# A change to a kernel

A Trainium2 kernel in raw Bass. Each change is traced through the code before it is run; then its result is given, and at the end why.

## The inputs

From the reference program:

~~~python
D_MODEL = 1024
BATCH = 1
SEQ = 256
DEPTH = 2
DEC_BATCH = 8
DEC_SEQ = 8
PAST_LEN = 1024
PAGE_SIZE = 128
N_META = 16
N_HEADS = 16
N_KV_HEADS = 2
HEAD_DIM = D_MODEL // N_HEADS
GROUP = N_HEADS // N_KV_HEADS
ATT_W = N_HEADS * HEAD_DIM
KV_W = N_KV_HEADS * HEAD_DIM
WINDOW = 128
BLOCK = 128
ATT_SCALE = HEAD_DIM ** -0.5
REC_W = 5 * D_MODEL // 4
REC_BLOCKS = 16
REC_BW = REC_W // REC_BLOCKS
CONV_W = 4
LRU_C = 8.0
D_FF = 3 * D_MODEL
N_EXPERTS = 8
TOP_K = 2
EXPERT_FF = 3 * D_MODEL // 2
N_DENSE = (DEPTH + 1) // 2
N_MOE = DEPTH // 2
IN_SIZES = (ATT_W, KV_W, KV_W, REC_W, REC_W, D_MODEL, D_MODEL)
IN_W = sum(IN_SIZES)
RMS_EPS = 1e-6
kernel_name = 'hybrid_swa_sink_rglru_moe_step'
~~~

The reference program's inputs, by name, type and shape:

~~~text
x_prompt: float32 [1, 256, 1024]
x_sample: float32 [8, 8, 1024]
cache_k: float32 [2, 8, 128, 2, 64]
cache_v: float32 [2, 8, 128, 2, 64]
state_conv: float32 [2, 8, 3, 1280]
state_rglru: float32 [2, 8, 1280]
meta_tokens: float32 [16, 1024]
ln_mix: float32 [2, 1024]
w_in: float32 [2, 1024, 5888]
attn_sinks: float32 [2, 16]
w_conv: float32 [2, 4, 1280]
b_conv: float32 [2, 1280]
w_rg_a: float32 [2, 16, 80, 80]
b_rg_a: float32 [2, 1280]
w_rg_i: float32 [2, 16, 80, 80]
b_rg_i: float32 [2, 1280]
rg_lambda: float32 [2, 1280]
w_att_proj: float32 [2, 1024, 1024]
w_rec_proj: float32 [2, 1280, 1024]
w_out: float32 [2, 1024, 1024]
ln_ffn: float32 [2, 1024]
w_ffn_gate: float32 [1, 1024, 3072]
w_ffn_up: float32 [1, 1024, 3072]
w_ffn_down: float32 [1, 3072, 1024]
w_router: float32 [1, 1024, 8]
b_router: float32 [1, 8]
w_exp_gate: float32 [1, 8, 1024, 1536]
w_exp_up: float32 [1, 8, 1024, 1536]
w_exp_down: float32 [1, 8, 1536, 1024]
ln_final: float32 [1024]
~~~

## The kernel

This version passes the check below. Parts that the changes do not touch are left out, as marked.

~~~python
from contextlib import ExitStack
import numpy as np
import concourse.bass as bass
from concourse import mybir
F32 = mybir.dt.float32
F32R = mybir.dt.float32r
I32 = mybir.dt.int32
U32 = mybir.dt.uint32
ALU = mybir.AluOpType
ACT = mybir.ActivationFunctionType
AX = mybir.AxisListType.X
P = 128
D = 1024
KD = D // P
# ... lines 15 to 17 left out
T = TP + TS
# ... lines 19 to 30 left out
EPS = 1e-6
BASE_ADDR = 16512
NT, TR = 3, T // 3
CH = 8 * P
N_IN = 46
N_G, N_A, N_R, N_O = 8, 8, 10, 8
# ... lines 37 to 51 left out
N_MIX = N_IN + N_G + N_A + N_R + N_O
# ... lines 53 to 59 left out
MRING, MSPLIT, LEAD = 18, 8, 7
# ... lines 61 to 109 left out
CONST_SIZES = [("ident", 128), ("ones", 128), ("mA", 256), ("mB", 256), ("mC", 144), ("mD", 136),
               ("tri", 128), ("iota", 128), ("rank", 24), ("valid", 24)]
# ... lines 112 to 114 left out
    out, at = {}, 0
# ... lines 116 to 126 left out
def build_step(nc, w_mix, w_ffn, w_moe, x_in, consts_in, par_in, misc_in, state_in, kc_in, vc_in,
               o_y, o_kp, o_vp, o_ks, o_vs, o_state):
    with ExitStack() as ctx:
# ... lines 130 to 132 left out
        def at(name, shape, dt, off):
            n = int(np.prod(shape[1:])) * 4
            assert off + n <= 212800, (name, off + n)
            used[name] = (off, off + n)
            return nc.alloc_sbuf_tensor_at(name, shape, dt, offset=base + off)
# ... lines 138 to 149 left out
        R_, E_, XC_, I_ = 127808, 142208, 156736, 171136
# ... lines 151 to 153 left out
        xc = at("xc", [P, KR, T], F32, XC_)
# ... lines 155 to 168 left out
        mgl = at("mgl", [P, KD, T], F32R, XC_)
# ... lines 170 to 172 left out
        rstd = at("rstd", [P, T], F32, I_ + 12096)
        xuh = at("xuh", [P, KD, T], F32R, 129536)
# ... lines 175 to 180 stand in the diff
        sg = [at(f"sg{i}", [P, T], F32, XC_ + 1344 * i) for i in range(2)]
        hh = at("hh", [P, T], F32, XC_ + 2688)
        gt = [at(f"gt{i}", [P, T], F32, XC_ + 4032 + 1344 * i) for i in range(2)]
        ut = at("ut", [P, T], F32, XC_ + 6720)
# ... lines 185 to 200 left out
        e9 = at("e9", [P, NE + 1], F32, 146720)
# ... lines 202 to 229 left out
        eps = small("eps", 1)
# ... lines 231 to 243 left out
        trir = small("trir", P, F32R); onesr = small("onesr", P, F32R); zero = small("zero", P)
        dump = small("dump", 1); tokoff = small("tokoff", NT)
        rms3 = small("rms3", NT); rt3 = small("rt3", NT)
        banks = ctx.enter_context(nc.psum_tensor("banks", [P, 8, 512], F32))
        ps = [banks[:, i, :] for i in range(8)]
        def sem(name):
            return ctx.enter_context(nc.semaphore(name))
        consts_loaded, par_loaded = sem("consts_loaded"), sem("par_loaded")
        x_loaded = [sem(f"x_loaded{i}") for i in range(4)]
        raw_loaded = [sem(f"raw_loaded{i}") for i in range(RING + 1)]
        mraw_loaded = [sem(f"mraw_loaded{i}") for i in range(MRING)]
        hi_done, lo_done, pe_chunk = sem("hi_done"), sem("lo_done"), sem("pe_chunk")
# ... lines 256 to 261 stand in the diff
        ext_history, ext_ready, conv_saved, xc_split = sem("ext_history"), sem("ext_ready"), sem("conv_saved"), sem("xc_split")
        gate_evac = sem("gate_evac")
# ... lines 264 to 273 left out
        h_saved, scan_done = sem("h_saved"), sem("scan_done")
        rec_ready, rec_hi, rec_split = sem("rec_ready"), sem("rec_hi"), sem("rec_split")
# ... lines 276 to 290 stand in the diff
        sel_built, idx_mm, idx_ready = sem("sel_built"), sem("idx_mm"), sem("idx_ready")
        cw_mm, cw_ready = sem("cw_mm"), sem("cw_ready")
# ... lines 293 to 300 left out
        def const(name):
            a, b = CONST[name]
            return cst[:, a:b]
        ident, ones = const("ident"), const("ones")
# ... lines 305 to 334 left out
        def _(sy):
# ... lines 336 to 343 left out
            sy.dma_start(cst[:, 0:256], consts_in[:, 0:256]).then_inc(consts_loaded, 16)
# ... lines 345 to 360 left out
            sy.dma_start(cst[:, 256:N_CONST], consts_in[:, 256:N_CONST]).then_inc(masks_loaded, 16)
            sy.dma_start(misc[:, :], misc_in).then_inc(masks_loaded, 16)
            mix(0, RING, N_MIX)
            stream(w_ffn, N_MIX, 0, N_FFN)
            mix(1, 0, N_MIX - RING)
            sy.wait_ge(pe_chunk, BASE[1] + C_O)
            sy.wait_ge(mg_split, 2 * KD)
            for j in range(MRING):
                if j in (4, 6, 8, 10):
                    c = N_MIX - RING + j // 2 - 2
# ... lines 371 to 387 left out
        def _(pool):
            def add_squares(n):
                def squares(k):
                    return ssq0[:, k, :] if n == 0 else ssq[k % 2][:, :]
                for k in range(1, KD):
                    pool.wait_ge(sq_done, KD * n + k + 1)
                    if k > 1:
                        pool.wait_ge(acc_done, (KD - 1) * n + k - 1)
                    pool.tensor_tensor(acc[:, :], squares(0) if k == 1 else acc[:, :], squares(k), ALU.add).then_inc(acc_done, 1)
            for l in range(2):
# ... lines 398 to 414 left out
                pool.tensor_copy(seqs(ext)[:, :, :, 0:3], stin[:, 0:240].rearrange("p (k b j) -> p k b j", k=KR, b=SB))\
# ... lines 416 to 422 stand in the diff
                else:
# ... lines 424 to 463 left out
            for k in range(1, KD - 1):
                pool.wait_ge(sq_done, KD * 3 + k + 1)
                if k > 1:
                    pool.wait_ge(acc_done, (KD - 1) * 3 + k - 1)
                pool.tensor_tensor(acc3[:, :], (ssq[0] if k == 1 else acc3)[:, :], ssq[k % 2][:, :], ALU.add).then_inc(acc_done, 1)
            for half, copied in ((0, tok_a), (1, tok_b)):
                for t in range(NT):
                    pool.wait_ge(copied, t + 1)
                    pool.dma_start(tok_d[TR * t:TR * t + TR, 512 * half:512 * half + 512], xt[0:TR, t, 512 * half:512 * half + 512])\
                        .then_inc(tok_written, 16)
            def slots_of(e):
                return bass.IndirectOffsetOnAxis(ap=idx[:, e:e + 1], axis=0)
            def idle(n):
                pool.tensor_tensor(spare[:, n:n + 1], zero[:, 0:1], zero[:, 0:1], ALU.add).then_inc(pool_passed, 1)
            def gather(e, r):
                pool.wait_ge(idx_ready, r * NE + (e + 1))
                idle(e - 1)
                pool.wait_ge(tok_written, 16 * (2 * NT + 1))
# ... lines 482 to 484 left out
            with pool.Fori(0, n_rounds) as r:
                for e in range(NE):
                    if e < NE - 1:
                        gather(e + 1, r)
                    if e == 0:
                        for t in range(NT):
                            pool.dma_start(ysum_d[TR * t:TR * t + TR, :].rearrange("p (a f) -> p a f", f=P),
                                           zeros[0:TR]).then_inc(zero_done, 16)
                        pool.dma_start(ysum_d[DUMP:DUMP + SLOTS, :].rearrange("p (a f) -> p a f", f=P), zeros).then_inc(zero_done, 16)
                    if e < NE - 1:
                        if e == 0:
                            pool.wait_ge(zero_done, r * (16 * (NT + 1)) + 16 * (NT + 1))
# ... lines 497 to 515 left out
        def _(act):
            def copy(out, in_):
                return nc.scalar.activation(out, in_, ACT.Copy)
            def hi(c, i=0, step=0):
                assert step % RING == 0
                if BASE[1] + N_MIX <= c:
                    return
                act.wait_ge(raw_loaded[slot(c)], i * (16 * step // RING) + loads(c))
                copy(whi[slot(c)][:, :, :], raw[slot(c)][:, :].rearrange("p (k n) -> p k n", n=P)).then_inc(hi_done, 1)
            def high(n, k):
# ... lines 526 to 531 left out
                nc.scalar.activation(xuh[:, k, :], x[:, k, :], ACT.Copy, scale=gain(n)[:, k:k + 1]).then_inc(xu_hi, 1)
            def square(n, k):
                if n == 0:
                    nc.scalar.activation(ssq0[:, k, :], x[:, k, :], ACT.Square).then_inc(sq_done, 1)
                    return
# ... lines 537 to 542 stand in the diff
            def second_hi(h):
                act.wait_ge(raw_loaded[1] if h else second_half, 16)
# ... lines 545 to 551 stand in the diff
            second_hi(0)
            high(0, KD - 2)
# ... lines 554 to 557 left out
            hi(2)
            for k in range(2, KD):
                square(0, k)
            hi(3)
            hi(4)
# ... lines 563 to 568 stand in the diff
                        for j in range(4):
                            c = c0 + m0 + j
                            hi(c + 2, i, 4)
                            act.wait_ge(pe_chunk, i * 4 + (c + 1))
                            copy(qkx[:, bass.ds(i * 4 + (tile0 + j), 1), kept(l)], ps[c % 2][:, kept(l)]).then_inc(z_evac, 1)
# ... lines 574 to 582 left out
                def pt_copy(u):
# ... lines 584 to 588 left out
                    if kind in "AB":
                        copy(pt[u % N_PT][:, :, :], src).then_inc(pt_copied, 2)
                    else:
                        few = 2 * (ATT_W[kind] - P)
                        copy(pt[u % N_PT][:, 0:2, :], src[:, 0:2, :]).then_inc(pt_copied, 1)
                        copy(pt[u % N_PT][0:few, 2, :], src[0:few, 2, :]).then_inc(pt_copied, 1)
                def out(u):
                    act.wait_ge(pv_mm, u0 + beside(u) + 1)
                    dst, src = att_part(u)
# ... lines 598 to 604 stand in the diff
                        hi(j + 4)
                    if 1 <= j <= KD:
                        act.wait_ge(nt_done, KD * l + j)
                        copy(xnh[:, j - 1, :], nt[:, j - 1, :]).then_inc(xhi_done, 1)
# ... lines 609 to 615 left out
                copy(vp[:, 0:2, :], ps[6][:, 0:256].rearrange("p (t n) -> p t n", t=2)).then_inc(v_ready, 1)
                copy(vp[0:2 * (TP - 256), 2, :], ps[6][0:2 * (TP - 256), 256:384]).then_inc(v_ready, 1)
                def new_rows():
                    act.wait_ge(vt_mm, 2 * l + 2)
                    for n in range(2):
                        copy(vnew[0:2 * SS, 4 * n:4 * n + 4, :], ps[6 + n][0:2 * SS, :].rearrange("p (b n) -> p b n", b=4)).then_inc(v_ready, 1)
                def evict(j):
                    act.wait_ge(pe_chunk, c0 + j + 1)
                    dst = qkx[:, j - N_U, kept(l)] if j < N_Q else gates[:, j - N_Q, kept(l)]
                    copy(dst, ps[(c0 + j) % 2][:, kept(l)]).then_inc(z_evac, 1)
                for b in range(N_SERIES + 1):
# ... lines 627 to 635 left out
                    hi(c0 + j + 2)
                    for n, u in enumerate(units(b)):
                        if n == 2:
                            evict(j)
                            hi(c0 + j + 3)
                        exps(u)
                    if b == N_SERIES:
                        evict(j)
                        hi(c0 + j + 3)
                    for n in (1, 2):
                        evict(j + n)
                        hi(c0 + j + n + 3)
# ... lines 648 to 688 left out
                def mult(a, b):
                    act.wait_ge(m2_done, 5 * l + b // 2)
                    nc.scalar.activation(mul[:, a:b, :], mul[:, a:b, :], ACT.Sqrt).then_inc(m_sqrt, 1)
                def att_high(half):
                    part = slice(4 * half, 4 * half + 4)
                    copy(atth[:, part, kept(l)], qkx[:, part, kept(l)]).then_inc(att_hi, 1)
                for pair in range(KR // 2):
# ... lines 696 to 701 left out
                    if pair == 3:
                        act.wait_ge(lo_done, c0 + C_Y + 2 + N_OWN_Y)
                        hi(c0 + C_Y + 7)
                hi(c0 + C_Y + 8)
                hi(c0 + C_Y + 9)
                mult(0, K1)
                mult(K1, KR)
                hi(c0 + C_A)
                gelu(0, 5)
                hi(c0 + C_A + 1)
# ... lines 712 to 714 left out
                def rec_high(t):
                    act.wait_ge(rec_ready, KR * l + t + 1)
                    copy(rech[:, t, kept(l)], rect[:, t, kept(l)]).then_inc(rec_hi, 1)
                for j in range(N_A):
                    hi(c0 + C_A + j + 2)
                    for t in REC_AT.get(j, ()):
                        rec_high(t)
                for j in range(N_R):
                    hi(c0 + C_R + j + 2)
                if l == 0:
                    for k in range(KD):
# ... lines 726 to 731 stand in the diff
                        q = m % 2
                        act.wait_ge(ffn_g, i * 2 + (m + 1))
                        if m >= 2:
# ... lines 735 to 741 stand in the diff
                        if j % 2 == 0:
                            gate_silu(j // 2)
                    with act.Fori(0, KF // 2 - 1) as i:
                        for j in range(4):
                            hi(f0 + 4 + j + 2, i, 4)
                            if j % 2 == 0:
                                gate_silu(2 + j // 2, i)
                    for k in range(KD):
                        hi(f0 + 2 * KF + 3 * k + 2)
                        hi(f0 + 2 * KF + 3 * k + 3)
                        hi(f0 + 2 * KF + 3 * k + 4)
                        high(2, k)
                        square(2, k)
            def mhi(q, r=0):
# ... lines 756 to 758 left out
                copy(mwhi[q % MSPLIT][:, :, :], mraw[q % MRING][:, :].rearrange("p (k n) -> p k n", n=512)).then_inc(mhi_done, 1)
            for k in range(KD):
                if k < KD - 2:
                    hi(c0 + C_O + k + 2)
                act.wait_ge(x_added, KD * 2 + k + 1)
                if k > 1:
                    act.wait_ge(acc_done, (KD - 1) * 3 + (1 if k == 2 else k - 2))
                nc.scalar.activation(ssq[k % 2][:, :], x[:, k, :], ACT.Square).then_inc(sq_done, 1)
                nc.scalar.activation(xg[k][:, :], x[:, k, :], ACT.Copy, scale=gain(3)[:, k:k + 1]).then_inc(xg_done, 1)
                if k in (3, 6):
# ... lines 769 to 775 stand in the diff
            for t in range(NT):
                copy(xt[0:TR, t, 0:512], ps[TOK_BANK[t]][0:TR, :]).then_inc(tok_a, 1)
            act.wait_ge(tok_mm, KD)
            for t in range(NT):
                copy(xt[0:TR, t, 512:D], ps[TOK_BANK[NT + t]][0:TR, :]).then_inc(tok_b, 1)
            act.wait_ge(top_gap, 1)
            nc.scalar.activation(e2[0:TR, :], dlt[0:TR, :], ACT.Exp).then_inc(top_exp, 1)
            nc.scalar.activation(sp_e[0:TR, 0:NT], rms3[0:TR, :], ACT.Silu)
            rounds = act.alloc_register("act_rounds")
            act.reg_mov(rounds, 1)
            def high_rows(e, f, r):
                act.wait_ge(xt_mm, r * (2 * NE) + (2 * e + f + 1))
                copy(xeh[e % 2][:, 4 * f:4 * f + 4, :], ps[5 + f][:, :].rearrange("p (k n) -> p k n", k=4)).then_inc(xe_hi, 1)
            def expert(e, r):
# ... lines 790 to 796 left out
                for j in range(N_EXP):
# ... lines 798 to 812 left out
                    if j in (12, 24, 30):
                        n = 3 * e + (12, 24, 30).index(j)
                        act.wait_ge(t_mm, r * (3 * NE) + (n + 1))
                        copy(hth[n % 2][:, :, :], ps[4][:, :].rearrange("p (k n) -> p k n", k=4)).then_inc(ht_hi, 1)
                    if not last and j in (24, 25):
                        high_rows(e + 1, j - 24, r)
                    if last and j == 12:
                        act.wait_ge(st_mm, r + 1)
                        copy(selt[:, :], ps[7][:, 0:T]).then_inc(st_evac, 1)
                if e:
                    act.wait_ge(scattered, r * (16 * (NE - 1)) + 16 * e)
                for h in range(2):
# ... lines 825 to 829 left out
                    if last and h:
                        nc.scalar.activation(rms3[:, 0:1], eps[:, :], ACT.Sqrt)
# ... lines 832 to 840 left out
            act.wait_ge(sumsq_done, 4)
            nc.scalar.activation(esg[:, 0:QUARTER], ps[0][:, 0:QUARTER], ACT.Sqrt, bias=eps[:, :], scale=1.0 / D).then_inc(rms_done, 1)
        @block.vector
        def _(ve):
# ... lines 845 to 850 left out
            def f32(t):
                return t.bitcast(F32)
            def lo(c, i=0, step_=0):
                assert step_ % RING == 0
                if BASE[1] + N_MIX <= c:
                    return
                ve.wait_ge(hi_done, i * step_ + (c + 1))
                v.tensor_tensor(wlo[slot(c)][:, :, :], raw[slot(c)][:, :].rearrange("p (k n) -> p k n", n=P),
                                f32(whi[slot(c)][:, :, :]), ALU.subtract).then_inc(lo_done, 1)
            def hi_lo(c, n=8):
# ... lines 861 to 864 left out
                v.tensor_tensor(wlo[slot(c)][:, 0:n, :], tiles, f32(whi[slot(c)][:, 0:n, :]), ALU.subtract).then_inc(lo_done, 1)
            def low(n, k):
# ... lines 867 to 872 stand in the diff
            def normal(n, k):
                if n == 4:
# ... lines 875 to 880 left out
            def normal_low(l, k):
                ve.wait_ge(xhi_done, KD * l + k + 1)
                v.tensor_tensor(xnl[:, k, :], nt[:, k, :], f32(xnh[:, k, :]), ALU.subtract).then_inc(xlo_done, 1)
# ... lines 884 to 913 left out
            def router_weights():
                step(v.memset(wr9[:, :, :], 0.0))
                v.tensor_tensor(wr9[:, :, 0:NE], wrt.rearrange("p (k n) -> p k n", n=NE),
                                gain(3).unsqueeze(2).to_broadcast([P, KD, NE]), ALU.mult).then_inc(router_set, 1)
                step(v.memset(e9[:, :], 0.0))
                v.memset(e9[:, NE:NE + 1], 1.0).then_inc(router_set, 1)
# ... lines 920 to 928 stand in the diff
                                f32(mwhi[q % MSPLIT][:, :, :]), ALU.subtract).then_inc(mlo_done, 1)
            def mhi_lo(q):
# ... lines 931 to 933 left out
                v.tensor_tensor(mwlo[q][:, :, :], mraw[q][:, :].rearrange("p (k n) -> p k n", n=512), f32(mwhi[q][:, :, :]),
                                ALU.subtract).then_inc(mlo_done, 1)
# ... lines 936 to 940 left out
            def second_lo(h):
# ... lines 942 to 949 stand in the diff
                low(0, k)
# ... lines 951 to 953 left out
            second_lo(0)
# ... lines 955 to 968 stand in the diff
                    v.tensor_tensor(qkx[:, 8 + j, :], ps[j % N_BANKS][:, 0:T], rstd[:, :], ALU.mult).then_inc(z_evac, 1)
# ... lines 970 to 982 left out
                def conv(t):
# ... lines 984 to 1001 left out
                    v.tensor_tensor(xcl[:, t, :], xc[:, t, :], f32(xch[:, t, :]), ALU.subtract).then_inc(xc_split, 1)
                def maxima(u):
                    kind, k = ATT_UNITS[u]
                    n, w, q = ATT_N[kind], ATT_W[kind], place(u)
                    mask = const("m" + kind)
# ... lines 1007 to 1019 left out
                    v.tensor_tensor(dsk[q][:, 0:n], neg[q][:, 0:n], ns, ALU.subtract).then_inc(s_neg, 1)
# ... lines 1021 to 1035 left out
                if l == 0:
                    ve.wait_ge(masks_loaded, 32)
# ... lines 1038 to 1106 left out
                for half in range(2):
                    part = slice(4 * half, 4 * half + 4)
                    ve.wait_ge(att_hi, 2 * l + half + 1)
                    v.tensor_tensor(attl[:, part, kept(l)], qkx[:, part, kept(l)], f32(atth[:, part, kept(l)]), ALU.subtract).then_inc(att_lo, 4)
# ... lines 1111 to 1122 left out
                def rec_low(t):
                    ve.wait_ge(rec_hi, KR * l + t + 1)
                    v.tensor_tensor(recl[:, t, kept(l)], rect[:, t, kept(l)], f32(rech[:, t, kept(l)]), ALU.subtract).then_inc(rec_split, 1)
# ... lines 1126 to 1146 left out
                for j in range(N_R):
# ... lines 1148 to 1153 left out
                    if done:
# ... lines 1155 to 1160 left out
                        v.tensor_tensor(mgl[:, m, kept(l)], gates[:, m, kept(l)], f32(mgh[:, m, kept(l)]), ALU.subtract).then_inc(mg_split, 1)
                        m += 1
                for m in range(KD):
# ... lines 1164 to 1166 left out
                    v.tensor_tensor(x[:, m, kept(l)], ps[m % 2][:, kept(l)], x[:, m, kept(l)], ALU.add).then_inc(x_added, 1)
                    if l == 0:
# ... lines 1169 to 1175 stand in the diff
                            v.memset(rr[:, :].bitcast(F32), 0.0).then_inc(iota_read, 1)
                            router_weights()
                        if m in (2, 3):
                            mhi_lo(m - 2)
# ... lines 1180 to 1186 stand in the diff
                        ve.wait_ge(pe_chunk, i * 4 + (f0 + 2 * m + 1))
                        if m >= 2:
                            ve.wait_ge(ffn_silu, i * 2 + (m - 1))
                        v.tensor_tensor(gt[q][:, :], ps[2 * q][:, 0:T], rstd[:, :], ALU.mult).then_inc(ffn_g, 1)
                    def hidden(m, i=0):
                        q = m % 2
                        ve.wait_ge(pe_chunk, i * 4 + (f0 + 2 * m + 2))
# ... lines 1194 to 1200 left out
                        v.tensor_tensor(hfl[:, bass.ds(i * 2 + m, 1), :], hh[:, :].unsqueeze(1),
                                        f32(hfh[:, bass.ds(i * 2 + m, 1), :]), ALU.subtract).then_inc(ffn_lo, 1)
                        ve.wait_ge(ffn_lo, i * 2 + (m + 1))
                    for j in range(4):
                        if j != 1:
                            lo(f0 + j + 2)
                        if j == 0:
                            lo(f0 + 3)
# ... lines 1209 to 1213 left out
                    with ve.Fori(0, KF // 2 - 1) as i:
                        for j in range(4):
                            lo(f0 + 4 + j + 2, i, 4)
# ... lines 1217 to 1220 left out
                    for m in range(KD):
                        c = f0 + 2 * KF + 3 * m + 2
# ... lines 1223 to 1235 left out
            step(v.tensor_tensor(e3(lg), brt[rows, :].rearrange("p (t e) -> p t e", e=NE), per_row(rms3), ALU.mult))
# ... lines 1237 to 1247 left out
            def select(e):
                for t in range(NT):
                    v.tensor_scalar(sel[rows, t, :], const("iota")[rows, :], 1.0, pm[rows, NE * t + e:NE * t + e + 1],
                                    ALU.add, ALU.is_equal).then_inc(sel_built, 1)
            def row_numbers():
                return v.tensor_tensor(rr[rows, :].rearrange("p (t e n) -> p t e n", t=NT, n=NR)[:, :, :, 0],
                                     tokoff[rows, :].unsqueeze(2).to_broadcast([TR, NT, NE]), e3(pm), ALU.subtract)
# ... lines 1255 to 1261 left out
            step(v.tensor_tensor(lg2[rows, :], oh2[rows, :], oh1[rows, :], ALU.subtract))
            step(v.tensor_tensor(lg2[rows, :], lg2[rows, :], lg[rows, :], ALU.mult))
            step(v.reciprocal(rt3[rows, :], rms3[rows, :]))
# ... lines 1265 to 1288 left out
            v.tensor_tensor(cols4[:, :, :, 4], per_row(rt3), f32(cols4[:, :, :, 3]), ALU.subtract).then_inc(cw_ready, 1)
            ve.wait_ge(rounds_ready, 1)
            n_rounds = ve.value_load(nit[0:1, 0:1], min_val=1, max_val=3)
            def low_rows(e, f, r):
                ve.wait_ge(xe_hi, r * (2 * NE) + (2 * e + f + 1))
                v.tensor_tensor(xel[e % 2][:, 4 * f:4 * f + 4, :], ps[5 + f][:, :].rearrange("p (k n) -> p k n", k=4),
                                f32(xeh[e % 2][:, 4 * f:4 * f + 4, :]), ALU.subtract).then_inc(xe_lo, 1)
            def expert(e, r):
# ... lines 1297 to 1303 left out
                for j in range(N_EXP):
# ... lines 1305 to 1328 left out
                    if j in (12, 24, 29):
                        n = 3 * e + (12, 24, 29).index(j)
                        ve.wait_ge(ht_hi, r * (3 * NE) + (n + 1))
                        v.tensor_tensor(htl[n % 2][:, :, :], ps[4][:, :].rearrange("p (k n) -> p k n", k=4),
                                        f32(hth[n % 2][:, :, :]), ALU.subtract).then_inc(ht_lo, 1)
# ... lines 1334 to 1339 left out
                    if last and j == 22:
                        ve.wait_ge(st_mm, r + 1)
                        v.tensor_scalar(pm[rows, :], pm[rows, :], float(SLOTS), None, ALU.subtract).then_inc(pm_next, 1)
# ... lines 1343 to 1346 left out
                if last:
                    ve.wait_ge(ye_hi, r * 2 + 1)
                    v.scalar_tensor_tensor(out=yel[:, :], in0=ps[2][:, :], scalar=scales[:, 2 * e:2 * e + 1],
                                           in1=f32(yeh[:, 0:512]), op0=ALU.mult, op1=ALU.subtract).then_inc(ye_lo, 1)
# ... lines 1351 to 1364 left out
        def _(pe):
            mm = nc.tensor.matmul
            def three(out, wh, wl, xh, xl, start, stop):
                mm(out, wh, xh, start=start, stop=False)
# ... lines 1369 to 1376 stand in the diff
                for k in range(8):
                    if c == 1 and k in (0, 4):
# ... lines 1379 to 1385 stand in the diff
                    if between is not None and k == 5:
                        between()
                ins.then_inc(pe_chunk, 1)
            def first_chunk():
                for k in range(8):
                    if k in (0, 4):
                        pe.wait_ge(lo_done if k else lo_half, 1)
# ... lines 1393 to 1399 stand in the diff
                c0, u0 = BASE[l], NU * l
                for j in range(N_U):
# ... lines 1402 to 1405 left out
                        continue
# ... lines 1407 to 1413 stand in the diff
                    chunk(c0 + j, ps[j % 2][:, kept(l)], xnh[:, :, kept(l)], xnl[:, :, kept(l)])
# ... lines 1415 to 1427 left out
                def scores(u):
# ... lines 1429 to 1443 left out
                    for i in range(2):
                        for g in range(2):
# ... lines 1446 to 1448 left out
                            if kind == "A":
                                ins = mm(bank[:, 128 * i:128 * i + 128], qkx[r, 2 * k + i, 0:128], qkx[r, 8, 0:128], start=True, stop=True)
                            elif kind == "D":
                                b = 2 * k + i
                                ins = mm(bank[64 * i:64 * i + 64, 0:ATT_W["D"]], qt[r, 128 + 64 * b:192 + 64 * b], kc[r, b, :], start=True, stop=True)
                            elif i == 0 and kind == "B":
                                ins = mm(bank[:, 0:256], qkx[r, k, 128:256], qkx[r, 8, 0:256], start=True, stop=True)
                            elif i == 0:
                                ins = mm(bank[:, 0:144], qt[r, 0:128], qkx[r, 8, 128:TP], start=True, stop=True)
# ... lines 1458 to 1474 left out
                def values(u):
# ... lines 1476 to 1487 left out
                    for i in range(2):
                        for g in range(2):
                            r = slice(64 * g, 64 * g + 64)
                            if kind == "A":
                                ins = mm(o[r, 128 * i:128 * i + 128], vp[:, 0, r], pt[q][:, 2 * g + i, :], start=True, stop=True)
# ... lines 1493 to 1575 left out
                for m in range(KR):
# ... lines 1577 to 1579 left out
                    chunk(c0 + C_Y + m, ps[m % 4][:, kept(l)], xnh[:, :, kept(l)], xnl[:, :, kept(l)])
                for m in range(N_A):
# ... lines 1582 to 1585 left out
                    chunk(c0 + C_A + m, ps[A_BANK[m]][:, kept(l)], atth[:, :, kept(l)], attl[:, :, kept(l)], ready=None if m else att_lo, count=KD * l)
# ... lines 1587 to 1598 left out
                def by_tokens(features, weights, stop=False):
                    for t in range(NT):
                        ins = mm(ps[7][0:TR, 9 * t:9 * t + 9], features[:, TR * t:TR * t + TR], weights, start=False, stop=stop and t == NT - 1)
                    return ins
                def products(k):
                    if k == 0:
                        mm(ps[7][0:TR, 0:9 * NT], zero[:, 0:TR], zero[:, 0:9 * NT], start=True, stop=False)
                    pe.wait_ge(x_added, 16 + k + 1)
                    by_tokens(x[:, k, :], wr9[:, k, :])
# ... lines 1608 to 1613 left out
                def earlier_squares():
                    pe.wait_ge(acc_done, (KD - 1) * 3 + KD - 2)
                    by_tokens(acc3[:, :], e9[:, :])
                for m in range(N_O):
# ... lines 1618 to 1630 stand in the diff
                    f0 = N_MIX
                    def gate_up(m, i=0):
# ... lines 1633 to 1642 stand in the diff
                    with pe.Fori(0, KF // 2 - 1) as i:
                        gate_up(2, i)
                        gate_up(3, i)
                    with pe.Fori(0, 2) as i:
                        for j in range(12):
# ... lines 1648 to 1652 left out
                            chunk(f0 + 2 * KF + j, ps[4 + m % 2][:, 0:T], hfh[:, 8 * third:8 * third + 8, :],
                                  hfl[:, 8 * third:8 * third + 8, :], i, 12, third == 0, third == 2)
# ... lines 1655 to 1661 stand in the diff
            for k in range(KD):
                feature_rows(k)
# ... lines 1664 to 1667 left out
            mm(ps[4][0:TR, 0:24], trir[0:TR, 0:TR], msk[0:TR, 0:24], start=True, stop=False)
            mm(ps[4][0:TR, 8:24], onesr[0:TR, 0:TR], msk[0:TR, 0:16], start=False, stop=False)
            mm(ps[4][0:TR, 16:24], onesr[0:TR, 0:TR], msk[0:TR, 0:8], start=False, stop=True).then_inc(pos_mm, 1)
            for s in range(NT):
                ins = mm(ps[7][0:TR, 128:136], onesr[0:TR, 0:TR], msk[0:TR, NE * s:NE * s + NE], start=s == 0, stop=s == NT - 1)
            ins.then_inc(pos_mm, 1)
            def slot_rows(e, bank=7):
                for t in range(NT):
                    ins = mm(ps[bank][:, 0:NR], sel[0:TR, t, :], rr[0:TR, NR * (NE * t + e):NR * (NE * t + e) + NR],
# ... lines 1677 to 1679 left out
            def chosen_rows(r):
                for f in range(2):
                    pe.wait_ge((tok_a, tok_b)[f], NT)
                    for t in range(NT):
                        pe.wait_ge(sel_built, r * (NT * NE) + t + 1)
                        for k in range(4):
                            at_ = 512 * f + P * k
                            ins = mm(ps[5 + f][:, P * k:P * k + P], xt[0:TR, t, at_:at_ + P], sel[0:TR, t, :].bitcast(F32),
# ... lines 1688 to 1694 left out
            def expert(e, r):
                c0 = e * N_EXP
                def passes(j, lhs_h, lhs_l, out, n, start, stop, low_rows=None):
                    hi, lo = mwhi[(c0 + j) % MSPLIT], mwlo[(c0 + j) % MRING]
                    mm(out, lhs_h, hi[:, n, :], start=start, stop=False)
                    mm(out, lhs_h, lo[:, n, :], start=False, stop=False)
                    if low_rows is not None:
                        pe.wait_ge(xe_lo, low_rows)
                    return mm(out, lhs_l, hi[:, n, :], start=False, stop=stop)
# ... lines 1704 to 1752 left out
                def sums(m):
# ... lines 1754 to 1804 left out
                if last:
# ... lines 1806 to 1810 left out
                    for m in range(4):
                        out = ps[SC_BANK[m]][:, OUT]
                        mm(out, yeh[:, P * m:P * m + P], selt[:, OUT], start=True, stop=False)
                        mm(out, yel[:, P * m:P * m + P], selt[:, OUT], start=False, stop=True).then_inc(sc_mm, 1)
# ... lines 1815 to 1830 left out
            ins.then_inc(sumsq_done, 1)
# ... lines 1832 to 1938 left out
~~~

## The check

Each version is built for the chip and then run in the instruction-level simulator with its race detector on. The run must end, and the outputs must be finite and agree with the reference within bounds. A version can fail by a data race, a semaphore race, a deadlock, NaN or inf, wrong values, a read of memory that it has not written, or a refusal by the build. The simulator fills memory that was never written with NaN and refuses most reads of bytes that still belong to an earlier tile.

## Change 1, to the kernel above

~~~diff
--- before.py
+++ after.py
@@ -175,6 +175,8 @@
         xul = at("xul", [P, KD, T], F32R, I_)
         ssq = [at(f"ssq{i}", [P, T], F32, XC_ + 10752 + 1344 * i) for i in range(2)]
         acc = at("acc", [P, T], F32, I_ + 10752)
+        acch = at("acch", [P, T], F32R, XC_ + 10752)
+        accl = at("accl", [P, T], F32R, XC_ + 12096)
         ssq0 = at("ssq0", [P, KD, T], F32, 92864)
         hfh = at("hfh", [P, KF, T], F32R, 65024)
         hfl = at("hfl", [P, KF, T], F32R, 97280)
@@ -256,6 +258,7 @@
         raw_half, second_half, hi_half, lo_half = sem("raw_half"), sem("second_half"), sem("hi_half"), sem("lo_half")
         mhi_done, mlo_done, mpe_chunk = sem("mhi_done"), sem("mlo_done"), sem("mpe_chunk")
         sq_done, acc_done, sumsq_done, rms_done = sem("sq_done"), sem("acc_done"), sem("sumsq_done"), sem("rms_done")
+        acc_hi, acc_lo = sem("acc_hi"), sem("acc_lo")
         xu_hi, xu_lo = sem("xu_hi"), sem("xu_lo")
         nt_done, xhi_done, xlo_done = sem("nt_done"), sem("xhi_done"), sem("xlo_done")
         x_added, z_evac = sem("x_added"), sem("z_evac")
@@ -276,15 +279,14 @@
         ffn_g, ffn_u, ffn_silu = sem("ffn_g"), sem("ffn_u"), sem("ffn_silu")
         ffn_h, ffn_hi, ffn_lo = sem("ffn_h"), sem("ffn_hi"), sem("ffn_lo")
         act_step, dve_step = sem("act_step"), sem("dve_step")
-        eps_set, masks_loaded = sem("eps_set"), sem("masks_loaded")
+        masks_loaded = sem("masks_loaded")
         c_ready, sp_exp = sem("c_ready"), sem("sp_exp")
-        iota_mm, iota_read, router_set = sem("iota_mm"), sem("iota_read"), sem("router_set")
+        router_mm, iota_read, router_set = sem("router_mm"), sem("iota_read"), sem("router_set")
         xg_done, pm_next = sem("xg_done"), sem("pm_next")
         mhi_own, pool_passed = sem("mhi_own"), sem("pool_passed")
         tok_mm, tok_a, tok_b = sem("tok_mm"), sem("tok_a"), sem("tok_b")
-        tok_written, zero_set, zero_done = sem("tok_written"), sem("zero_set"), sem("zero_done")
+        tok_written, numbers_set, zero_done = sem("tok_written"), sem("numbers_set"), sem("zero_done")
         edges_mm, whole_mm = sem("edges_mm"), sem("whole_mm")
-        logits_mm = sem("logits_mm")
         rms3_done = sem("rms3_done")
         top_gap, top_exp, mask_ready = sem("top_gap"), sem("top_exp"), sem("mask_ready")
         pos_mm, rounds_ready, counts_read = sem("pos_mm"), sem("rounds_ready"), sem("counts_read")
@@ -416,7 +418,7 @@
                     .then_inc(ext_history, 1)
                 pool.wait_ge(pe_chunk, BASE[l] + N_U)
                 if l == 0:
-                    pool.wait_ge(zero_set, 1)
+                    pool.wait_ge(numbers_set, 2)
                     zeros = zero[:, :].unsqueeze(1).to_broadcast([P, D // P, P])
                     pool.dma_start(tok_d[DUMP:DUMP + SLOTS, :].rearrange("p (a f) -> p a f", f=P), zeros).then_inc(tok_written, 16)
                     pool.memset(vp[:, 2, :], 0.0).then_inc(v_zero, 1)
@@ -537,6 +539,9 @@
                 act.wait_ge(x_added, KD * (n - 1) + k + 1)
                 act.wait_ge(acc_done, (KD - 1) * n + max(k - 1, 0))
                 nc.scalar.activation(ssq[k % 2][:, :], x[:, k, :], ACT.Square).then_inc(sq_done, 1)
+            def total_high(n):
+                act.wait_ge(acc_done, (KD - 1) * (n + 1))
+                copy(acch[:, :], acc[:, :]).then_inc(acc_hi, 1)
             def root(n):
                 act.wait_ge(sumsq_done, n + 1)
                 nc.scalar.activation(rms[:, :], ps[7][:, 0:T], ACT.Sqrt, bias=eps[:, :], scale=1.0 / D).then_inc(rms_done, 1)
@@ -545,7 +550,7 @@
                 copy(whi[1][:, 4 * h:4 * h + 4, :], raw[1][:, 512 * h:512 * h + 512].rearrange("p (k n) -> p k n", n=P))\
                     .then_inc(hi_done if h else hi_half, 1)
             act.dma_start(par[:, :, :], par_in).then_inc(par_loaded, 16)
-            act.wait_ge(eps_set, 1)
+            act.wait_ge(numbers_set, 1)
             nc.scalar.activation(rms3[:, 0:1], eps[:, :], ACT.Sqrt).then_inc(hi_done, 1)
             for k in range(KD - 2):
                 high(0, k)
@@ -563,6 +568,11 @@
             hi(5)
             for l in range(2):
                 c0, u0 = BASE[l], NU * l
+                if l:
+                    nc.scalar.activation(rms3[:, 0:1], eps[:, :], ACT.Sqrt)
+                total_high(2 * l)
+                if l:
+                    hi(c0 + 2)
                 root(2 * l)
                 def project(m0, n, tile0):
                     with act.Fori(0, n // 4) as i:
@@ -598,7 +608,8 @@
                     copy(dst, src).then_inc(o_evac, 1)
                 for j in range(N_U):
                     if l:
-                        hi(c0 + j + 2)
+                        if j:
+                            hi(c0 + j + 2)
                     elif j in (0, 2):
                         hi(6 + j // 2)
                     elif 4 <= j <= 9:
@@ -726,6 +737,9 @@
                         hi(c0 + C_O + k + 2)
                         high(1, k)
                         square(1, k)
+                    nc.scalar.activation(rms3[:, 0:1], eps[:, :], ACT.Sqrt)
+                    total_high(1)
+                    hi(N_MIX + 2)
                     root(1)
                     f0 = N_MIX
                     def gate_silu(m, i=0):
@@ -735,7 +749,7 @@
                             act.wait_ge(ffn_h, i * 2 + (m - 1))
                         nc.scalar.activation(sg[q][:, :], gt[q][:, :], ACT.Silu).then_inc(ffn_silu, 1)
                     for j in range(4):
-                        if j != 1:
+                        if j > 1:
                             hi(f0 + j + 2)
                         if j == 0:
                             hi(f0 + 3)
@@ -769,7 +783,7 @@
                     mhi({3: 2, 6: 3}[k])
                 if k == 5:
                     nc.scalar.activation(rms3[:, 0:1], eps[:, :], ACT.Sqrt)
-            act.wait_ge(logits_mm, 1)
+            act.wait_ge(router_mm, 2)
             nc.scalar.activation(rms3[0:TR, :], ps[7][0:TR, 0:9 * NT].rearrange("p (t n) -> p t n", n=9)[:, :, 8], ACT.Sqrt,
                                  bias=eps[0:TR, :], scale=1.0 / D).then_inc(rms3_done, 1)
             act.wait_ge(tok_mm, KD // 2)
@@ -867,6 +881,9 @@
                 ve.wait_ge(xu_hi, KD * n + k + 1)
                 v.scalar_tensor_tensor(out=xul[:, k, :], in0=x[:, k, :], scalar=gain(n)[:, k:k + 1], in1=f32(xuh[:, k, :]),
                                        op0=ALU.mult, op1=ALU.subtract).then_inc(xu_lo, 1)
+            def total_low(n):
+                ve.wait_ge(acc_hi, n + 1)
+                v.tensor_tensor(accl[:, :], acc[:, :], f32(acch[:, :]), ALU.subtract).then_inc(acc_lo, 1)
             def reciprocal(n):
                 ve.wait_ge(rms_done, n + 1)
                 step(v.reciprocal(rstd[:, :], rms[:, :]))
@@ -920,9 +937,8 @@
                 order = const("rank")[:, 0:NE]
                 step(v.tensor_tensor(tlt[:, :, :], order.unsqueeze(1).to_broadcast([P, NE, NE]), order.unsqueeze(2).to_broadcast([P, NE, NE]),
                                      ALU.is_gt))
-            def one_numbers():
+            def triangle():
                 v.tensor_copy(trir[:, :], const("tri")).then_inc(router_set, 1)
-                v.tensor_copy(onesr[:, :], ones).then_inc(router_set, 1)
             def mlo(q, r=0):
                 ve.wait_ge(mhi_done, r * N_MOE + (q + 1 - N_OWN))
                 v.tensor_tensor(mwlo[q % MRING][:, :, :], mraw[q % MRING][:, :].rearrange("p (k n) -> p k n", n=512),
@@ -942,8 +958,8 @@
                 ve.wait_ge(hi_done if h else hi_half, 2 if h else 1)
                 v.tensor_tensor(wlo[1][:, 4 * h:4 * h + 4, :], raw[1][:, 512 * h:512 * h + 512].rearrange("p (k n) -> p k n", n=P),
                                 f32(whi[1][:, 4 * h:4 * h + 4, :]), ALU.subtract).then_inc(lo_done if h else lo_half, 1)
-            v.memset(eps[:, :], EPS).then_inc(eps_set, 1)
-            v.memset(zero[:, :], 0.0).then_inc(zero_set, 1)
+            v.memset(eps[:, :], EPS).then_inc(numbers_set, 1)
+            v.memset(zero[:, :], 0.0).then_inc(numbers_set, 1)
             ve.wait_ge(par_loaded, 16)
             first_scaled(0)
             for k in range(3):
@@ -955,14 +971,20 @@
             low(0, KD - 2)
             low(0, KD - 1)
             second_lo(1)
+            ve.wait_ge(consts_loaded, 16)
+            v.tensor_copy(onesr[:, :], ones).then_inc(numbers_set, 1)
             for l in range(2):
                 c0, u0 = BASE[l], NU * l
                 for j in range(N_U):
                     if l:
+                        if j == 0:
+                            total_low(2)
                         lo(c0 + j + 2)
                     else:
                         for c in {0: (2, 3, 4, 5), 1: (6,), 3: (7,)}.get(j, (j + 3,) if 5 <= j <= 10 else ()):
                             lo(c)
+                        if j == 0:
+                            total_low(0)
                     if j == 0:
                         reciprocal(2 * l)
                     ve.wait_ge(pe_chunk, c0 + j + 1)
@@ -1169,7 +1191,7 @@
                         low(1, m)
                     if l == 1:
                         if m == 0:
-                            ve.wait_ge(iota_mm, 1)
+                            ve.wait_ge(router_mm, 1)
                             v.tensor_scalar(dump[:, :], ps[6][:, 0:1], float(DUMP), None, ALU.add).then_inc(iota_read, 1)
                             for t in range(NT):
                                 step(v.tensor_scalar(tokoff[:, t:t + 1], ps[6][:, 0:1], float(TR * t + 1 - DUMP), None, ALU.add))
@@ -1180,7 +1202,8 @@
                         if m in (5, 7):
                             mlo({5: 2, 7: 3}[m])
                 if l == 0:
-                    one_numbers()
+                    triangle()
+                    total_low(1)
                     f0 = N_MIX
                     def gate_scaled(m, i=0):
                         q = m % 2
@@ -1369,8 +1392,11 @@
                 mm(out, wh, xl, start=False, stop=False)
                 return mm(out, wl, xh, start=False, stop=stop)
             def sum_squares(n):
-                pe.wait_ge(acc_done, (KD - 1) * (n + 1))
-                mm(ps[7][:, 0:T], ones, acc[:, :], start=True, stop=True).then_inc(sumsq_done, 1)
+                if n == 0:
+                    pe.wait_ge(numbers_set, 3)
+                pe.wait_ge(acc_lo, n + 1)
+                mm(ps[7][:, 0:T], onesr[:, :], acch[:, :], start=True, stop=False)
+                mm(ps[7][:, 0:T], onesr[:, :], accl[:, :], start=False, stop=True).then_inc(sumsq_done, 1)
             def chunk(c, out, xh, xl, i=0, step_=0, start=True, stop=True, ready=None, count=0, sums=None, between=None):
                 if c > 1:
                     pe.wait_ge(lo_done, i * step_ + (c + 1))
@@ -1379,7 +1405,7 @@
                         pe.wait_ge(lo_done if k else lo_half, 2)
                     if ready is not None:
                         pe.wait_ge(ready, count + k + 1)
-                    if k == (3 if sums == 0 else 7) and sums is not None:
+                    if k == (5 if sums == 0 else 3) and sums is not None:
                         sum_squares(sums)
                     ins = three(out, whi[slot(c)][:, k, :], wlo[slot(c)][:, k, :], xh[:, k, :], xl[:, k, :],
                                 start and k == 0, stop and k == 7)
@@ -1393,7 +1419,7 @@
                     pe.wait_ge(x_loaded[k // 2], 16)
                     ins = mm(ps[0][:, 0:T], raw[0][:, P * k:P * k + P], x[:, k, :], start=k == 0, stop=k == 7)
                 ins.then_inc(pe_chunk, 1)
-            pe.wait_ge(zero_set, 1)
+            pe.wait_ge(numbers_set, 2)
             for n in range(N_WARM[0]):
                 mm(ps[7][:, 0:P], zero[:, :], zero[:, :], start=True, stop=True)
             for l in range(2):
@@ -1407,7 +1433,7 @@
                     if l == 0 and j == 4:
                         pe.wait_ge(consts_loaded, 16)
                     chunk(c0 + j, ps[j % N_BANKS][:, 0:T], xuh, xul, ready=xu_lo if j == 1 - l else None, count=16 * l,
-                          sums=2 * l if j == (0 if l else 4) else None)
+                          sums=2 * l if j == (1 if l else 4) else None)
                 pe.wait_ge(xlo_done, KD * (l + 1))
                 for j in range(N_U, C_H):
                     pe.wait_ge(z_evac, N_IN * l + j - 1)
@@ -1618,13 +1644,13 @@
                     if m >= 2:
                         pe.wait_ge(x_added, 16 * l + m - 1)
                     if l == 1 and m == 0:
-                        pe.wait_ge(router_set, 2)
-                        mm(ps[6][:, 0:1], const("tri"), ones[:, 0:1], start=True, stop=True).then_inc(iota_mm, 1)
+                        pe.wait_ge(router_set, 1)
+                        mm(ps[6][:, 0:1], const("tri"), ones[:, 0:1], start=True, stop=True).then_inc(router_mm, 1)
                     chunk(c0 + C_O + m, ps[m % 2][:, kept(l)], mgh[:, :, kept(l)], mgl[:, :, kept(l)], ready=None if m else mg_split, count=KD * l,
                           between=earlier_squares if l == 1 and m == N_O - 1 else None)
                     if l == 1 and m == 1:
                         pe.wait_ge(iota_read, 2)
-                        pe.wait_ge(router_set, 4)
+                        pe.wait_ge(router_set, 3)
                     if l == 1 and 0 < m < N_O - 1:
                         products(m - 1)
                 if l == 0:
@@ -1633,10 +1659,10 @@
                         q = m % 2
                         if m >= 2:
                             pe.wait_ge(ffn_g, i * 2 + (m - 1))
-                        chunk(f0 + 2 * m, ps[2 * q][:, 0:T], xuh, xul, i, 4, ready=None if m else xu_lo, count=KD, sums=None if m else 1)
+                        chunk(f0 + 2 * m, ps[2 * q][:, 0:T], xuh, xul, i, 4, ready=None if m else xu_lo, count=KD)
                         if m >= 2:
                             pe.wait_ge(ffn_u, i * 2 + (m - 1))
-                        chunk(f0 + 2 * m + 1, ps[2 * q + 1][:, 0:T], xuh, xul, i, 4)
+                        chunk(f0 + 2 * m + 1, ps[2 * q + 1][:, 0:T], xuh, xul, i, 4, sums=None if m else 1)
                     pe.wait_ge(x_added, KD - 1)
                     gate_up(0)
                     gate_up(1)
@@ -1655,7 +1681,7 @@
             products(KD - 2)
             products(KD - 1)
             pe.wait_ge(sq_done, KD * 4)
-            by_tokens(ssq[(KD - 1) % 2][:, :], e9[:, :], stop=True).then_inc(logits_mm, 1)
+            by_tokens(ssq[(KD - 1) % 2][:, :], e9[:, :], stop=True).then_inc(router_mm, 1)
             def keep_clock(count):
                 for n in range(count):
                     mm(ps[1][:, :], onesr[:, :], mwhi[0][:, n % 2, :], start=True, stop=True)
~~~

### Trace

Step 1. Hunks in order.
- 175: adds `acch` at `XC_ + 10752` and `accl` at `XC_ + 12096`, both F32R.
- 256, 276: adds `acc_hi`, `acc_lo`. `eps_set` and `zero_set` become `numbers_set`; `iota_mm` and `logits_mm` become `router_mm`.
- 416: Pool waits `numbers_set` 2.
- 537: ACT gains `total_high`. 545: ACT waits `numbers_set` 1.
- 563, 598: for l=1, a dummy Sqrt on `rms3`, `total_high(2)` and `hi(c0 + 2)` stand before `root`; the j=0 `hi` is removed.
- 726, 735: the same before `root(1)` with `hi(N_MIX + 2)`; the loop test becomes `j > 1`.
- 769: ACT waits `router_mm` 2.
- 867: DVE gains `total_low`. 920: `one_numbers` becomes `triangle`.
- 942, 955: `numbers_set` increments, an early `onesr` copy, and `total_low(0)` and `total_low(2)` calls.
- 1169, 1180: DVE waits `router_mm` 1; `triangle()` and `total_low(1)`.
- 1369, 1379: two F32R matmuls in ps[7]; their place in a chunk becomes k=5 or k=3.
- 1393 to 1655: PE waits, `sums` at j=1 for l=1 and in chunk f0+1, `router_set` counts 1 and 3.

Step 2. Addresses. 1344 bytes per row tile gives T=336. `acch` covers 167488..168832 and `accl` 168832..170176, exactly `ssq[0]` and `ssq[1]` and the last two rows of `xc` (10 rows, 156736..170176). `mgl` ends at 167488; `ut` ends at 164800. Neither touches them. `acc` (I_+10752..12096) lies between `xul` and `rstd`. No SBUF growth.

Step 3. Does `acch` overwrite a square still being read? For n=1, squares 6 and 7 sit in `ssq[0]` and `ssq[1]`. Pool's seven adds raise `acc_done` to 14. `act.wait_ge(acc_done, (KD - 1) * (n + 1))` waits 14, so both reads have completed. `accl` follows through `acc_hi` 2. For n=2 the counts are 21 and 3. For n=0 the squares are in `ssq0`, at 92864.

Step 4. Who overwrites `acch` and `accl` while PE reads? Next are `square(2, k)` on ACT, after `root(1)` waited `sumsq_done` 2, and `conv` on DVE, after `reciprocal(2 * l)` waited `rms_done`. `square(1, k)` is behind `root(0)`. Increments sit on the second matmul and matmuls complete in order, so the first has also read its operands. Other tenants of this region at the start, if any, are in left-out lines; no printed tenant conflicts.

Step 5. Who overwrites `acc` before `total_low` has read it? Pool's first add of n=1 waits `sq_done` 10; those squares wait `x_added`, which DVE raises after `total_low(0)`. The n=2 squares need `x_added` above 8, raised after `total_low(1)`. The PE read that was removed needs no cover.

Step 6. `numbers_set`. All three increments are on DVE, a strict FIFO: eps 1, zero 2, onesr 3. ACT's wait for 1 can only be met by eps; Pool and PE waiting for 2 have zero. PE waits 3 before its first `onesr` read. Later increments come from no other printed line.

Step 7. The `onesr` copy reads `ones`, columns 128..256 of `cst`; the DMA of 0:256 gives `consts_loaded` 16, and DVE waits 16. Can that wait block the start? It stands after `second_lo(1)`, so chunks 0 and 1 do not need it, and the constants DMA stands before `mix(0, RING, N_MIX)`, the first printed call that streams the ring. No cycle is visible.

Step 8. l=0 progress. ACT: `hi(5)`, then `total_high(0)` with `acc_done` 7, its eight squares already issued, then `root(0)`. DVE: `lo(2)` to `lo(5)`, `total_low(0)`, `reciprocal(0)`. PE: chunk 4 needs `lo_done` 5, then at k=5 `numbers_set` 3 and `acc_lo` 1. `hi(5)` needs raw slot reuse at worst behind chunk 1. Chunk 1 needs only the early halves and `xu_lo`. None of these waits depends on `root(0)`.

Step 9. FFN start. `hi(c0+C_O+k+2)` ends at N_MIX+1, the new call makes N_MIX+2, j=0 makes +3, j=2 makes +4, j=3 makes +5, and the Fori starts at +6. The numbering is unbroken. DVE issues `total_low(1)`, then lo +2, +3. PE reaches the sum in chunk f0+1 at k=3, needing `lo_done` f0+2, raised before `total_low(1)`, and `acc_lo` 2. Then `root(1)` releases `hi(f0+3)`. The second gate chunk waits for no evacuation when m=0. `sums=None if m else 1` stays out of the Fori, where m is 2 or 3.

Step 10. l=1 start. The FFN tail at k=7 issues 2*KF+23, 24 and 25 past f0, so the last is c0+1. Then comes `hi(c0 + 2)`, and the loop resumes at j=1 with c0+3. DVE does `total_low(2)` before `lo(c0+2)`. Chunk c0 needs `lo_done` c0+1; chunk c0+1 needs c0+2; both are already supplied. At k=3 PE waits `acc_lo` 3, from `acc_hi` 3, from `acc_done` 21. Does chunk c0+1 need the j=0 evacuation, which waits for this very sum? Its bank is ps[1 % N_BANKS]. At l=0 the sum was already in chunk 4 ahead of any evacuation, so at least five banks are available; the exact wait is left out.

Step 11. PSUM. ps[7] gets start=True then start=False over the same 336 columns, 1344 of 2048 bytes. The surrounding group is in banks 0..3 or another low bank, so clearing bank 7's bits does not harm it. `root` reads only after `sumsq_done`.

Step 12. Operands and values. Both matmuls have F32R on both sides; `acch` is produced by an ACT copy, `accl` by a DVE subtract and `onesr` by a DVE copy, each writing F32R. Ones are exact, and high plus low keeps the sum of squares about as exact as the split used in the chunks.

Step 13. `router_mm`: the iota matmul gives 1, the last token product gives 2, both on PE in order. DVE's 1 precedes the second increment's meaning, and ACT's 2 needs both. `router_set`: `triangle` 1, `router_weights` two more, 3; the PE wait of 3 matches. `const("tri")` is loaded since DVE passed `masks_loaded` 32 before `triangle`. `onesr` in the router is covered by the earlier PE wait of 3.

Step 14. The dummy Sqrt writes `rms3[:, 0:1]` from `eps`, which ACT already waited for. The real use of `rms3` comes after l=1, rewritten by ACT and announced by `rms3_done`. No printed reader of `rms3` lies between.

Step 15. Forecast. No fault was found in counts, order or aliases. The riskiest access is DVE's write of `accl` over `ssq[1]`, closed by `act.wait_ge(acc_done, (KD - 1) * (n + 1))` and `ve.wait_ge(acc_hi, n + 1)`. What remains is unseen tenants of 167488..170176 during the first sum, and the unseen bank wait at j=1. The version is expected to pass.

Verdict before the run: it passes the check (chance of passing: 86 in 100).

### Result

The version passed the check. It also gave the right result on a Trainium2 chip.

## Why change 1 passed

A near version deadlocked:

~~~text
DeadlockException: Deadlock detected!
simulate(): machine quiescent with 27 timeline(s) still parked — deadlock:
  core 0 I-13201: parked on SemWait { wait: SyncWait { sync_type: semaphore, id: 204, ant_name: Some("router_set"), wait_mode: sem_ge_imm, wait_value: Some(2), wait_reg: None }, receive_overhead_ns: 29 }
  core 0 I-2385: parked on SemWait { wait: SyncWait { sync_type: semaphore, id: 150, ant_name: Some("x_added"), wait_mode: sem_ge_imm, wait_value: Some(17), wait_reg: None }, receive_overhead_ns: 8 }
[cut]
~~~

From that version to this one:

~~~diff
--- before.py
+++ after.py
@@ -1645,5 +1645,5 @@
                         pe.wait_ge(x_added, 16 * l + m - 1)
                     if l == 1 and m == 0:
-                        pe.wait_ge(router_set, 2)
+                        pe.wait_ge(router_set, 1)
                         mm(ps[6][:, 0:1], const("tri"), ones[:, 0:1], start=True, stop=True).then_inc(router_mm, 1)
                     chunk(c0 + C_O + m, ps[m % 2][:, kept(l)], mgh[:, :, kept(l)], mgl[:, :, kept(l)], ready=None if m else mg_split, count=KD * l,
~~~

The easiest place to break was the lowered `router_set` count. `one_numbers` gave two increments. `triangle` gives one, because the `onesr` copy now increments `numbers_set`. The other two come from `router_weights`, which the Vector engine runs at l=1, m=0, after the chunk's `x_added` and after `ve.wait_ge(router_mm, 1)`. That wait needs the iota matmul, so only one increment can precede that matmul. `pe.wait_ge(router_set, 1)` asks for exactly that one; the later `pe.wait_ge(router_set, 3)` takes the total.

The near version kept `pe.wait_ge(router_set, 2)`. Its message shows I-13201 parked on `router_set` at 2, which is this PE wait. The first output chunk of l=1 then never runs, so `x_added` stays at 16. I-2385 is parked on `x_added` at 17, likely the scalar engine's `act.wait_ge(x_added, KD * 2 + k + 1)` at k=0. The rule, that a wait may not count an increment which itself depends on an instruction behind that wait on the waiting engine, comes from the code and the message.

The reused bytes hold too: `act.wait_ge(acc_done, (KD - 1) * (n + 1))` closes the squares before `acch` is written, and `accl` follows `acc_hi`.

The trace in hindsight. The forecast was right. Steps 3, 5, 6, 8, 9 and 10 close the alias, count and progress questions. Step 13 reached the total, "`triangle` 1, `router_weights` two more, 3", but tested only the wait for 3. It never asked whether the iota matmul's wait for 1 could be met before `router_weights`, which waits for that same matmul; this was the place that deadlocked nearby. Steps 4 and 10 rested on left-out lines: any other users of 167488..170176 during the first sum, and the bank wait at j=1. The pass shows neither fails in that run; the chip result agrees.

To carry over. When a change moves one increment of a counted semaphore elsewhere, recount each wait on it separately, and check that no increment it counts comes from code that itself waits for the waiting engine's next instruction.
